# A change to a kernel

A Trainium2 kernel in raw Bass. Each change is traced through the code before it is run; then its result is given, and at the end why.

## The inputs

From the reference program:

~~~python
D_MODEL = 1024
BATCH = 1
SEQ = 1024
DEPTH = 2
N_META = 16
GRID_W = 64
N_MIXERS = 3
RMS_EPS = 1e-6
NA_HEADS = 16
NA_HEAD_DIM = D_MODEL // NA_HEADS
WIN_H = 8
WIN_W = 16
COL_QBLOCK = WIN_W
COL_KBLOCK = 2 * WIN_W
GQA_Q_HEADS = 16
GQA_KV_HEADS = 4
GQA_HEAD_DIM = D_MODEL // GQA_Q_HEADS
Q_BLOCK = 128
ROPE_THETA = 10000.0
ML_HEADS = 4
ML_QK_DIM = D_MODEL // (2 * ML_HEADS)
ML_V_DIM = D_MODEL // ML_HEADS
ML_CHUNK = 64
FFN_RAW = -(-8 * D_MODEL // 3)
FFN_HIDDEN = -(-FFN_RAW // 256) * 256
kernel_name = 'hybrid_natten_gqa_mlstm_encoder'
_drawn_inputs = setup_inputs
def setup_inputs(seed: int = 0) -> dict:
    key = jax.random.key(seed)
    ks = jax.random.split(key, 24)
    f32 = jnp.float32
    n_a = len(range(0, DEPTH, N_MIXERS))
    n_b = len(range(1, DEPTH, N_MIXERS))
    n_c = len(range(2, DEPTH, N_MIXERS))
    def w(k, shape, fan_in):
        return jax.random.normal(k, shape, f32) * (fan_in ** -0.5)
    def gain(k, shape):
        return 1.0 + 0.05 * jax.random.normal(k, shape, f32)
    gqa_cols = (GQA_Q_HEADS + 2 * GQA_KV_HEADS) * GQA_HEAD_DIM
    ml_cols = 2 * ML_HEADS * ML_QK_DIM + 2 * ML_HEADS * ML_V_DIM + 4 * ML_HEADS
    ib = 0.1 * jax.random.normal(ks[15], (n_c, 2, ML_HEADS), f32)
    fb = jnp.linspace(3.0, 6.0, ML_HEADS, dtype=f32) + 0.1 * jax.random.normal(ks[16], (n_c, 2, ML_HEADS), f32)
    c_gate_bias = jnp.stack([ib[:, 0], fb[:, 0], ib[:, 1], fb[:, 1]], axis=1)
    return {
        'x': jax.random.normal(ks[0], (BATCH, SEQ, D_MODEL), f32),
        'meta_tokens': jax.random.normal(ks[1], (N_META, D_MODEL), f32),
        'norm_mix': gain(ks[2], (DEPTH, D_MODEL)),
        'norm_ffn': gain(ks[3], (DEPTH, D_MODEL)),
        'norm_final': gain(ks[4], (D_MODEL,)),
        'a_w_qkv': w(ks[5], (n_a, D_MODEL, 3 * D_MODEL), D_MODEL),
        'a_rel_bias': 0.5 * jax.random.normal(ks[6], (n_a, NA_HEADS, 2 * WIN_H - 1, 2 * WIN_W - 1), f32),
        'a_meta_bias': 0.1 * jax.random.normal(ks[7], (n_a, NA_HEADS, N_META), f32),
        'a_w_o': w(ks[8], (n_a, D_MODEL, D_MODEL), D_MODEL),
        'b_w_qkv': w(ks[9], (n_b, D_MODEL, gqa_cols), D_MODEL),
        'b_q_norm': gain(ks[10], (n_b, GQA_HEAD_DIM)),
        'b_k_norm': gain(ks[11], (n_b, GQA_HEAD_DIM)),
        'b_w_o': w(ks[12], (n_b, D_MODEL, D_MODEL), D_MODEL),
        'c_w_in': w(ks[13], (n_c, D_MODEL, ml_cols), D_MODEL),
        'c_gate_bias': c_gate_bias,
        'c_out_norm': gain(ks[14], (n_c, ML_HEADS * ML_V_DIM)),
        'c_w_o': w(ks[17], (n_c, ML_HEADS * ML_V_DIM, D_MODEL), ML_HEADS * ML_V_DIM),
        'ffn_w1': w(ks[18], (DEPTH, D_MODEL, FFN_HIDDEN), D_MODEL),
        'ffn_w3': w(ks[19], (DEPTH, D_MODEL, FFN_HIDDEN), D_MODEL),
        'ffn_w2': w(ks[20], (DEPTH, FFN_HIDDEN, D_MODEL), FFN_HIDDEN),
    }
def setup_inputs(seed=0):
    import zlib
    import numpy as np
    out = dict(_drawn_inputs(seed))
    spreads = {}
    factors = {'norm_mix': 3.271, 'a_meta_bias': 8.0, 'b_q_norm': 8.0, 'b_k_norm': 8.0}
    for name, (base, spread) in spreads.items():
        noise = np.random.default_rng([zlib.crc32(name.encode()), seed]).standard_normal(out[name].shape)
        drawn = base * np.exp(spread * noise) if base else spread * noise
        out[name] = __import__('jax').numpy.asarray(drawn.astype(out[name].dtype))
    for name, factor in factors.items():
        out[name] = (out[name] * factor).astype(out[name].dtype)
    return out
~~~

## The kernel

This version passes the check below. Parts that the changes do not touch are left out, as marked.

~~~python
from contextlib import ExitStack
import numpy as np
import concourse.bass as bass
from concourse import mybir
from concourse.alu_op_type import AluOpType as ALU
F32 = mybir.dt.float32
F32R = mybir.dt.float32r
BF16 = mybir.dt.bfloat16
ACT = mybir.ActivationFunctionType
AX = mybir.AxisListType
P = 128
D = 1024
# ... lines 13 to 17 left out
CW = 348
TP = NB * CW
BANKS = [(NB, CW), (2, 512)]
# ... lines 21 to 28 left out
WC = 32
# ... lines 30 to 34 left out
HD = 64
# ... lines 36 to 48 left out
NG = 4
GH = NH // NG
QB = 512
NBP = GH * GRID // (2 * QB)
KT = 9
STEPS = NBP * KT
MT = GH * GRID // P
# ... lines 56 to 62 stand in the diff
H_AT = [3, 5, 7, 10, 12, 14, 16, 19, 21, 23]
L_AT = [6, 13, 16, 22, 24]
RCP_AT = [1, 3]
# ... lines 66 to 91 left out
def build(nc, A, C, out):
    es = ExitStack()
    with es:
        def sem(name):
            return es.enter_context(nc.semaphore(name))
        def sb(name, shape, dt, stack=None):
            return (stack or es).enter_context(nc.sbuf_tensor(name, shape, dt))
# ... lines 99 to 104 left out
        PS = es.enter_context(nc.psum_tensor("PS", [P, 8, 512], F32))
        D0, D1 = 0, 3
        STAT_AT = [D1, D1, 5, D1]
        OB = (5, 3)
        wraw = sb("wraw", [P, 2, 512], F32)
        wh = sb("wh", [P, 2, 512], F32R)
# ... lines 111 to 116 stand in the diff
        gnb = sb("gnb", [P, 2], F32)
        ssx = sb("ssx", [P, 9], F32)
        ssv = sb("ssv", [P, 9], F32)
        ssy = sb("ssy", [P, 9], F32)
        sst = sb("sst", [P, 9], F32)
        with ExitStack() as st:
            sb("odd_operands", [P, QW + 2 * TW], F32R, st)
            vg = [sb("vg0", [P, KT, HD], F32, st), sb("vg1", [P, KT, HD], F32, st)]
            rcp = sb("rcp", [P, QB], F32, st)
            sb("uh_rest", [P, KC * TP - QW - 2 * TW - 2 * KT * HD - QB], F32, st)
            sb("odd_queries", [P, QW], F32R, st)
# ... lines 128 to 135 stand in the diff
            c22_ = sb("ffn0_block22", [P, 4, CW], F32, st)
            sb("uh_end", [P, 2 * TP - 4 * CW], F32, st)
            c11 = sb("ffn0_block11", [P, 4, CW], F32, st)
            sb("ul_middle", [P, 6 * TP - 4 * CW], F32, st)
            c21 = sb("ffn0_block21", [P, 4, CW], F32, st)
        uh = sb("uh", [P, KC, TP], F32R)
        ul = sb("ul", [P, KC, TP], F32R)
        with ExitStack() as st_h:
            h = sb("h", [P, KC, TP], F32, st_h)
            with ExitStack() as st:
# ... lines 146 to 148 left out
            with ExitStack() as st:
                with ExitStack() as st2:
                    sqf1 = sb("sqf1", [P, 2, GRID], F32, st2)
                at1 = sb("at1", [P, 2, GRID], F32, st)
                with ExitStack() as st2:
                    fin = sb("fin", [P, OUTS, D], F32, st2)
                with ExitStack() as st2:
# ... lines 156 to 163 left out
                with ExitStack() as st2:
# ... lines 165 to 169 left out
            with ExitStack() as st:
# ... lines 171 to 173 left out
                with ExitStack() as st2:
                    u30 = sb("u30", [P, CW], F32, st2)
                    c220 = sb("c220", [P, CW], F32, st2)
# ... lines 177 to 189 left out
            s1s = [ssq[:, 0:CW], ssq[:, 0:512]]
            u2s = [ssq[:, CW:2 * CW], ssq[:, 512:1024]]
# ... lines 192 to 196 left out
            def sum_part(l, t, i):
                if l:
                    return t[:, i, :, :]
                return t[:, 2:6, :].rearrange("p k t -> p (k t)")[:, 4 * CW * i:4 * CW * i + 4 * CW].rearrange(
                    "p (k c) -> p k c", c=CW)
# ... lines 202 to 212 left out
        with ExitStack() as st:
# ... lines 214 to 231 left out
        with ExitStack() as st:
            with ExitStack() as st2:
# ... lines 234 to 237 left out
            with ExitStack() as st2:
                pf = sb("pf", [P, PB, 2, QB], F32, st2)
# ... lines 240 to 242 left out
            with ExitStack() as st2:
                oh = sb("oh", [P, KC, GRID], F32R, st2)
            qc = sb("qc", [P, 2 * NG, GRID], F32, st)
            with ExitStack() as st2:
# ... lines 247 to 249 left out
            with ExitStack() as st2:
                sqw = sb("sqw", [P, 2, GRID], F32, st2)
            kvc = sb("kvc", [P, NG, TP], F32, st)
            y_gq = sb("y_gq", [P, QB], F32, st)
            epsx = sb("epsx", [P, QB], F32, st)
# ... lines 255 to 257 left out
            v_gq, r_gq = ssq[:, 0:QB], ssq[:, QB:2 * QB]
# ... lines 259 to 261 left out
            qx = [qx0[:, :], ulf[:, 0:QW]]
# ... lines 263 to 268 left out
        def raw(i):
            g, c = divmod(i, 3)
            return kvc[:, g, :] if c == 2 else qc[:, 2 * g + c, :]
# ... lines 272 to 285 left out
        s_un = sem("unit_multiplied")
# ... lines 287 to 328 left out
        U_NA, U_WO, U_FF, U_GQ = 0, [48, 300], [64, 316], 276
        G_NA, G_GQ = 1, 45
        G_WO, G_FF = [25, G_GQ], [34, G_GQ + 9]
        G_ST = [0, 33, G_GQ - 1, G_FF[1] - 1, G_FF[1] + 10]
        U_S = [U_FF[0] + 8, U_FF[1] + 8]
        U_L = [U_S[0] + OPS[0] * ITS, U_S[1] + OPS[1] * ITS]
        MADE = [0, U_GQ - U_S[0]]
# ... lines 336 to 341 left out
        w_kv = w_qkv_b[:, :, NH * HD:].rearrange("p k (s c) -> p k s c", s=2)
# ... lines 343 to 369 left out
        s_osp0 = sem("o_parts_spilled")
        s_gc = sem("gqa_consts_loaded")
# ... lines 372 to 378 stand in the diff
        s_rl = [sem("turned_chunk_even_loaded"), sem("turned_chunk_odd_loaded")]
        s_ga = sem("head_squares_summed")
# ... lines 381 to 383 left out
        s_ra = sem("rope_added")
        s_vf = sem("v_scaled")
        s_sp = sem("head_rstd_spread")
        s_mt = sem("chunk_scaled")
# ... lines 388 to 390 left out
        s_vgh = sem("gqa_v_by_key")
        s_gqh = sem("gqa_hi_made")
        s_gql = sem("gqa_lo_made")
        s_mx = sem("max_scores_done")
        s_mr = sem("max_taken")
        s_mrow = sem("max_row_spread")
        s_mset = sem("max_row_set")
# ... lines 398 to 403 left out
        s_gs1 = sem("gqa_hi_parts")
# ... lines 405 to 433 left out
        def _(sp):
            def fetch(n, slot, src):
                if not (isinstance(n, int) and n < 2):
                    sp.wait_ge(s_wrd, n - 1)
                if len(src.shape) == 4:
                    dst = wraw[:, slot, :].rearrange("p (k s c) -> p k s c", s=2, c=HD)
# ... lines 440 to 512 left out
            sp.dma_start(ident[:, :], C["ident"]).then_inc(s_id, 16)
# ... lines 514 to 524 left out
            sp.dma_start(shifted[:, 0:NH * ARR * EW].rearrange("c (h n) -> h c n", h=NH),
                         bias_table.rearrange("h (b n) -> h b n", b=1).to_broadcast([NH, CB, ARR * EW])
                         ).then_inc(s_brow, 16)
            sp.dma_start(shifted[:, NH * ARR * EW:NH * ARR * EW + 1], ident[0:CB, P - 1:P],
# ... lines 529 to 561 left out
            def turn(i):
                sp.wait_ge(s_qraw, i + 1)
                if i >= 2:
                    sp.wait_ge(s_ra, i - 1)
# ... lines 566 to 604 left out
        def _(po):
            def split(n, slot, loads, w=512):
# ... lines 607 to 609 left out
                nc.gpsimd.tensor_tensor(wh[:, slot, 0:w], wraw[:, slot, 0:w],
                                        ones[:, 0:1].to_broadcast([P, w]), ALU.mult).then_inc(s_whi, 1)
# ... lines 612 to 744 left out
            def zero_odd():
# ... lines 746 to 748 left out
                for a in range(0, QW, GRID):
                    nc.gpsimd.tensor_copy(qx[1][64:P, a:a + GRID], zero[64:P, :]).then_inc(s_z1, 1)
# ... lines 751 to 761 left out
            po.wait_ge(s_un, U_GQ + 2 * ITEMS)
# ... lines 763 to 786 left out
            def lo_part(g, part):
                par = g % 2
                po.wait_ge(s_gqh, 5 * g + (part + 1))
                if part == 0:
                    nc.gpsimd.tensor_tensor(ks[par][64:128, 0:TP], kvc[0:64, g, :],
                                            ks[par][0:64, 0:TP].bitcast(F32), ALU.subtract).then_inc(s_gql, 1)
# ... lines 793 to 796 left out
                nc.gpsimd.tensor_tensor(qx[par][0:64, GRID * hh:GRID * hh + GRID], qc[r, 2 * g + c, :],
                                        qh[par][r, GRID * hh:GRID * hh + GRID].bitcast(F32),
                                        ALU.subtract).then_inc(s_gql, 1)
            for g in range(NG):
                for s in range(STEPS):
# ... lines 802 to 809 left out
                    if s in L_AT and g + 1 < NG:
                        po.wait_ge(s_pacc, PADD * n + min(kt, PADD))
                        lo_part(g + 1, L_AT.index(s))
                        po.wait_ge(s_gql, 5 * (g + 1) + L_AT.index(s) + 1)
# ... lines 814 to 816 left out
        def _(pe):
# ... lines 818 to 840 left out
            def dense_of_new_u(n, k, need, l=0, set_=D0):
                if need:
                    pe.wait_ge(s_df, need)
                xh, xl = chunks(u_hi[k]), chunks(u_lo[k])
                unit(n, 0, set_, xh, xl, range(0, 4), True, False, l, KC * k)
                if k != 2:
                    stat(k)
                unit(n + 1, 1, set_, xh, xl, range(4, 8), False, True, l, KC * k)
                if k == 2:
                    stat(k)
# ... lines 851 to 1048 left out
            for i in range(9):
                turn_x(0, i)
                if i == 5:
                    pe.wait_ge(s_graw, 80)
                    nc.tensor.transpose(PS[:, 0, 0:5 * KC], graw[:, :], ident[0:5 * KC, 0:5 * KC]).then_inc(s_gt, 1)
# ... lines 1054 to 1056 left out
            def filler(n, c, need):
# ... lines 1058 to 1063 left out
                for ti, (w, x) in enumerate(((a, uhc), (a, ulc), (b, uhc))):
                    for bk in range(NB):
                        mm = nc.tensor.matmul(PS[:, D0 + bk, 0:width(0, bk)], w,
                                              x[c][:, bk * CW:bk * CW + width(0, bk)],
# ... lines 1068 to 1094 left out
            def probs(p, v, vfills):
                for hd in range(2):
# ... lines 1097 to 1104 left out
                    if v == 8:
                        at_ = [0]
                    elif v % 2:
                        at_ = [384, 0, 128, 256]
                    else:
                        at_ = [WC, WC + 128, WC + 256, 0]
                    for c, a in enumerate(at_):
                        mm = nc.tensor.transpose(PS[:, 3 + hd, P * c:P * c + P], pb[:, n % 4, a:a + P], ident[:, :])
                    mm.then_inc(s_tf, 1)
            def v_fill(p, f, tiles_done):
# ... lines 1115 to 1122 left out
                for c, t in enumerate(range(4 * f, min(4 * f + 4, TILES))):
                    mm = nc.tensor.transpose(PS[:, 3 + f % 2, P * c:P * c + P], vt[:, t, :], ident[:, :])
# ... lines 1125 to 1157 left out
            for p in range(NPAIR):
                for v in range(9):
                    done = iter(range(sum(FILL_AT[:v]), 24))
                    def fill():
# ... lines 1162 to 1164 left out
                        elif k in O_FILL:
# ... lines 1166 to 1174 left out
                    elif p:
# ... lines 1176 to 1198 left out
            def head_sums(i, bank):
                c = i % 3
                pe.wait_ge(s_gc, 32)
                pe.wait_ge(s_qsq, i + 1)
                for j in range(3 if c == 2 else 2):
                    mm = nc.tensor.matmul(PS[32 * j:32 * j + 32, bank, 0:NT[j]], selb[:, c, :],
                                          sqb[:, i % 2, QB * j:QB * j + NT[j]], start=True, stop=True,
                                          skip_group_check=True)
                mm.then_inc(s_ga, 1)
# ... lines 1208 to 1211 left out
            def spread_chunk(g, c):
                n = 3 * g + (c + 1) % 3
                pe.wait_ge(s_grc, g + 1)
                if n:
                    pe.wait_ge(s_mt, n)
                mm = head_rstd(g, c, 0, PS[:, 6, :])
                mm = head_rstd(g, c, 1, PS[:, 7, :])
                if c == 2:
                    mm = head_rstd(g, c, 2, PS[:, 2, QB - NT[2]:QB])
                mm.then_inc(s_sp, 1)
            def qkv_item(i):
                g, c = divmod(i, 3)
# ... lines 1224 to 1229 stand in the diff
                    if part == 1:
                        if i > 1:
                            pe.wait_ge(s_va, taken(i - 2))
                        else:
                            pe.wait_ge(s_df, G_GQ)
                        done = 3 * max(g - 1, 0) if c < 2 else 3 * g - 1
                        if g and done:
                            pe.wait_ge(s_mt, done)
                        head_sums(i - 1, 6)
                    if g and c and part >= 2:
                        pe.wait_ge(s_va, taken(i - 1))
                        if c == 1:
# ... lines 1242 to 1259 stand in the diff
                mm.then_inc(s_mx, 1)
# ... lines 1261 to 1267 stand in the diff
            def p_sums(n):
                pe.wait_ge(s_dacc, DADD * (n + 1))
                pe.wait_ge(s_mset, 2 * min(n + 2, NBP * NG))
                for e in range(2):
                    nc.tensor.matmul(PS[64 * e:64 * e + 64, 4, :], ones[:, 0:HD], accd[:, e, :],
                                     start=True, stop=True).then_inc(s_sum, 1)
# ... lines 1274 to 1284 stand in the diff
                if n == 0:
                    if kt == 7:
                        pe.wait_ge(s_grc, NG)
                        pe.wait_ge(s_va, taken(ITEMS - 1))
                        head_rstd(last, 2, 2, PS[:, 3, 0:NT[2]]).then_inc(s_sp, 1)
                    return
                if kt in (6, 8):
                    half = (kt - 6) // 2
                    pe.wait_ge(s_gob, 2 * n)
                    if half:
                        pe.wait_ge(s_mt, 3 * last + 2 * n)
                    head_rstd(last, n - 1, half, PS[:, OB[(n - 1) % 2], :]).then_inc(s_sp, 1)
            def scores(s, e):
                n, kt = divmod(s, KT)
                g, bp = divmod(n, NBP)
                par = g % 2
                c, half = divmod(bp, 2)
# ... lines 1302 to 1307 stand in the diff
                    mm = nc.tensor.matmul(PS[:, 6 + e, :], k[:, P * kt:P * kt + P], q[:, q0:q0 + QB],
                                          start=(i == 0), stop=(i == 1))
                mm.then_inc(s_sc, 1)
            def p_v(s):
# ... lines 1312 to 1316 left out
                if kt == 0 and 1 <= n <= 4:
                    pe.wait_ge(s_mt, 3 * (NG - 1) + 2 * n - 1)
                for e in range(2):
# ... lines 1320 to 1345 stand in the diff
                last = n == NBP * NG - 1
                if bp == 0 and kt == 0:
                    pe.wait_ge(s_vgh, 3 * g + 3)
# ... lines 1349 to 1353 left out
                if kt == ROW_AT[0] + 1 and bp in V_AT and g + 1 < NG:
                    pe.wait_ge(s_mset, 2 * n + 3)
                    v_by_key(g + 1, V_AT.index(bp))
# ... lines 1357 to 1359 left out
                if bp == NBP - 1 and kt == 0 and not last:
                    pe.wait_ge(s_gql, 5 * g + 10)
                    pe.wait_ge(s_gqh, 5 * g + 10)
                if kt < BT and not last:
                    tile_max(n + 1, kt)
                if n < 4:
                    late_spread(n, kt)
                if kt == ROW_AT[0] and not last:
                    if n:
                        pe.wait_ge(s_grcp, 2 * n)
                    max_row(n + 1, 0)
                if kt == ROW_AT[1] and not last:
                    pe.wait_ge(s_mset, 2 * n + 3)
                    if bp in V_AT and g + 1 < NG:
                        pe.wait_ge(s_vgh, 3 * g + (4 + V_AT.index(bp)))
                    max_row(n + 1, 1)
# ... lines 1376 to 1386 left out
            for i in range(8):
# ... lines 1388 to 1392 left out
                for f in range(2):
                    for c in range(4):
                        mm = nc.tensor.transpose(PS[:, F_BANK[i % 4][f], P * c:P * c + P],
                                                 hg[:, 4 * f + c, tile_tokens(i)], ident[:, :])
                    mm.then_inc(s_ft, 1)
        @block.scalar
        def _(act):
            def squares(k, m, buf, sem_, need):
# ... lines 1401 to 1407 left out
                if k == 4:
                    nc.scalar.activation(hg[:, m, :], h[:, m, 0:GRID], ACT.Copy,
                                         scale=gains[:, 4, m:m + 1]).then_inc(s_hg, 1)
                if k < 4:
                    if k == 2 and m >= 6:
                        act.wait_ge(s_un, U_GQ)
                    nc.scalar.activation(u_hi[k][:, m, 0:t], h[:, m, 0:t], ACT.Copy,
# ... lines 1415 to 1419 left out
            def ffn(l):
# ... lines 1421 to 1426 left out
                def block_hi(i):
                    b11_, b12_, b21_, b22_ = blocks[l]
                    nc.scalar.activation(t_hi[l][i], (b11_, b22_, b12_, b21_)[i], ACT.Copy).then_inc(s_tbh, 1)
                def hi(n, o, r):
                    act.wait_ge(s_un, n + (o - ring))
                    nc.scalar.activation(whr[l][(o + 1) % ring], rb[l][r], ACT.Copy).then_inc(s_xhi, 1)
# ... lines 1433 to 1436 left out
                def snap(n, o, q):
                    act.wait_ge(s_un, n + o)
                    nc.scalar.activation(s1s[l], PS[:, QBANK[l][q][0], 0:cw], ACT.Copy).then_inc(s_snap, 1)
                def g_hi(b, c, g):
                    act.wait_ge(s_gm, c)
                    nc.scalar.activation(g2h[l][g][:, b, tok], at[l][:, b, tok], ACT.Copy).then_inc(s_gh, 1)
# ... lines 1443 to 1472 left out
                for k in range(KC):
                    for e in range(2):
                        dst = ((b11_, b12_), (b21_, b22_))[k // 4][e]
                        nc.scalar.activation(dst[:, k % 4, :], h[:, k, cw * e:cw * e + cw], ACT.Copy,
# ... lines 1477 to 1579 left out
            def x_squares(f, i):
# ... lines 1581 to 1585 left out
                elif i < 8:
# ... lines 1587 to 1589 left out
            def first_hi(m):
                nc.scalar.activation(uh[:, m, :], h[:, m, :], ACT.Copy,
# ... lines 1592 to 1598 left out
            for i in (4, 6, 7):
                act.wait_ge(s_xt, 10 + i)
                nc.scalar.activation(x_rows(i), PS[:, 4 + (9 + i) % 4, :].rearrange(
                    "p (k r c) -> p k r c", c=HR, r=ROWS), ACT.Copy).then_inc(s_xca, 1)
# ... lines 1603 to 1616 left out
            def key_order(p):
# ... lines 1618 to 1622 left out
                nc.scalar.activation(grid, ssq[:, 0:GRID].rearrange("p (j r c) -> p r j c", j=NJ, c=CB),
                                     ACT.Copy).then_inc(s_kn, 1)
                for row in (0, ROWS + 1):
                    for c0 in (8, 32):
                        nc.scalar.activation(kp[:, COLS * row + c0:COLS * row + c0 + META],
                                             ssq[:, GRID:T], ACT.Copy).then_inc(s_kn, 1)
# ... lines 1629 to 1635 left out
            def t_copy(p, v, hd):
                n = TILES * p + 2 * v + hd
                act.wait_ge(s_tf, n + 1)
                if v == 8:
                    act.wait_ge(s_pv, 5 * p)
                    nc.scalar.activation(pm[:, hd, :], PS[:, 3 + hd, 0:P], ACT.Copy).then_inc(s_th, 1)
# ... lines 1642 to 1645 left out
                elif p:
                    act.wait_ge(s_pv, 5 * (p - 1) + j + 3)
                nc.scalar.activation(pt[:, j % 2, hd, :, P * x:P * x + P],
                                     PS[:, 3 + hd, :].rearrange("p (c n) -> p c n", n=P), ACT.Copy).then_inc(s_th, 1)
            def o_copy(p, i):
# ... lines 1651 to 1655 left out
                nc.scalar.activation(dst[:, 512 * i:512 * i + n], PS[:, 5, 0:n], ACT.Copy).then_inc(s_ob, 1)
# ... lines 1657 to 1661 left out
            def v_copy3(p, f):
# ... lines 1663 to 1665 left out
                nc.scalar.activation(vx[:, 4 * f:4 * f + n, :], PS[:, 3, 0:P * n].rearrange("p (t d) -> p t d", t=n),
                                     ACT.Copy).then_inc(s_vca, 1)
# ... lines 1668 to 1703 left out
            def take_raw(i):
# ... lines 1705 to 1708 left out
                set_ = D1 if i % 2 else D0
                act.wait_ge(s_un, U_GQ + 2 * i + 2)
                nc.scalar.activation(banks(raw(i)[:, 0:n], l), PS[:, set_:set_ + nb, 0:cw], ACT.Copy,
# ... lines 1712 to 1714 left out
                nc.scalar.activation(banks(sqb[:, i % 2, 0:n], l), PS[:, set_:set_ + nb, 0:cw],
                                     ACT.Square).then_inc(s_qsq, 1)
# ... lines 1717 to 1720 left out
                nc.scalar.activation(y_gq[0:96, :], v_gq[0:96, :], ACT.Sqrt).then_inc(s_gsr, 1)
            def set_max(n, e):
                g, bp = divmod(n, NBP)
# ... lines 1724 to 1730 stand in the diff
                    nc.scalar.activation(ks[par][0:64, 0:TP], kvc[0:64, g, :], ACT.Copy).then_inc(s_gqh, 1)
                elif n == 1:
                    nc.scalar.activation(kx[par][0:64, 0:T], kvc[0:64, g, 0:T], ACT.Copy).then_inc(s_gs1, 1)
                else:
                    hh, half = divmod(n - 2, 2)
                    c, e = divmod(hh, 2)
                    if hh % 2 == 0 and half == 0:
                        act.wait_ge(s_mt, final(g, c))
                    q = slice(64 * half, 64 * half + 64)
                    nc.scalar.activation(qh[par][q, GRID * hh:GRID * hh + GRID], qc[64 * e:64 * e + 64, 2 * g + c, :],
                                         ACT.Copy).then_inc(s_gs1 if half == 0 else s_gqh, 1)
            def v_copy(g, par, f):
                act.wait_ge(s_vt, 3 * g + f + 1)
                n = min(4, KT - 4 * f)
                w = P if n == 4 else META
# ... lines 1746 to 1752 stand in the diff
                c, half = divmod(bp, 2)
                cols = slice(QB * half + a, QB * half + a + w)
                return nc.scalar.activation(oh[:, 2 * g + c, cols], ob2[:, c, cols], ACT.Copy)
# ... lines 1756 to 1769 left out
            for i in range(ITEMS):
# ... lines 1771 to 1777 left out
                if i == 4:
                    for n in range(2):
                        hi_part(0, 0, n)
# ... lines 1781 to 1799 stand in the diff
                exp(s, 1)
                if s == 1:
                    head_root(NG - 1)
                if kt in ROW_AT and n < NBP * NG - 1:
                    set_max(n + 1, ROW_AT.index(kt))
                if g + 1 < NG:
                    if at_ in H_AT:
                        hi_part(g + 1, (g + 1) % 2, H_AT.index(at_))
                    if kt == ROW_AT[0] + 1 and bp in V_AT:
                        v_copy(g + 1, (g + 1) % 2, V_AT.index(bp))
                if kt == O_HI_AT and n:
                    act.wait_ge(s_gob, 2 * n)
                    o_hi(n - 1, 0, QB).then_inc(s_goh, 1)
            for part in range(2):
                act.wait_ge(s_gob, 2 * (NBP * NG - 1) + part + 1)
                o_hi(NBP * NG - 1, part * QB // 2, QB // 2).then_inc(s_goh, 1)
# ... lines 1816 to 1821 left out
            for i in range(8):
# ... lines 1823 to 1825 left out
                nc.scalar.activation(fin[:, i % OUTS, 0:512], PS[:, F_BANK[i % 4][0], :], ACT.Copy,
                                     scale=ssv[:, i:i + 1]).then_inc(s_fca, 1)
        @block.vector
        def _(dve):
# ... lines 1830 to 1857 left out
            def rsqrt(k, buf):
# ... lines 1859 to 1863 left out
                if k == 2:
                    dve.wait_ge(s_df, G_GQ)
                    for j in range(3):
                        rows = slice(32 * j, 32 * j + 32)
                        nc.vector.tensor_scalar(epsx[rows, 0:NT[j]], rstd[rows, QB * j:QB * j + NT[j]], EPS, None,
# ... lines 1869 to 1872 left out
            def add_to_h(m, set_, need_sem, need, l):
# ... lines 1874 to 1876 left out
                nc.vector.tensor_tensor(hm, PS[:, set_:set_ + nb, 0:cw], hm, ALU.add).then_inc(s_df, 1)
            def ffn(l):
# ... lines 1879 to 1892 left out
                def taken(b, set_):
                    tt(banks(a_[:, b, tok], l), PS[:, set_:set_ + nb, 0:cw], banks(rstd[:, tok], l), ALU.mult, s_df)
                def gated(b, c, set_):
                    dve.wait_ge(s_sr, k0 + c)
                    tt(banks(a_[:, b, tok], l), PS[:, set_:set_ + nb, 0:cw], banks(a_[:, b, tok], l), ALU.mult, s_gm)
# ... lines 1898 to 1954 left out
                def down(m, set_, sem_, need, done):
# ... lines 1956 to 1983 left out
                with dve.Fori(0, ITS) as i:
                    n = nops * i + us
                    at_ = (3, 5) if l else (D0, D1)
# ... lines 1987 to 1990 left out
                    down(0, at_[0], *unit_sem(n, op(l, 0, 8), 4 * i, 0), s_ha)
                    gate_row(0, 2 * i + 4)
                    for m in range(1, KC):
                        down(m, at_[m % 2], *unit_sem(n, op(l, 0, 8), 4 * i, m), s_ha)
# ... lines 1995 to 1997 left out
                at_ = (D0, D1) if l else (2, 5)
# ... lines 1999 to 2006 left out
                down(0, at_[0], *unit_sem(n, op(l, 1, 15), 4 * i, 0), s_ha)
                g_lo(0, 2 * i + 4, 1)
                for m in range(1, KC):
                    down(m, at_[m % 2], *unit_sem(n, op(l, 1, 15), 4 * i, m), s_ha)
                for m in range(KC):
                    down(m, at_[m % 2], *unit_sem(n, op(l, 1, 19), 4 * i + 4, m), s_df)
# ... lines 2013 to 2031 left out
            nc.vector.memset(PS[:, :, width(0, 2):CW], 0.0).then_inc(s_pad, 1)
# ... lines 2033 to 2081 left out
            nc.vector.tensor_copy(rstd[:, GRID:TP], PS[:, D0 + 2, CW:CW + TP - GRID]).then_inc(s_df, 1)
# ... lines 2083 to 2090 left out
            def take_k(p):
                dve.wait_ge(s_un, 6 * p + 4)
                dve.wait_ge(s_kn, 5 * p)
                set_ = D0 if p else D1
# ... lines 2095 to 2139 left out
            for cls, at_ in ((0, 8), (1, 0)):
                nc.vector.tensor_scalar(mbn[:, :, cls, at_:at_ + META],
# ... lines 2142 to 2172 left out
            nc.vector.tensor_scalar(gnb[:, 0:1], gnb[:, 0:1], HD ** -0.5, None, ALU.mult).then_inc(s_gnb, 1)
# ... lines 2174 to 2178 left out
            def zero_even():
                nc.vector.memset(y_gq[:, :], 0.0).then_inc(s_z0, 1)
                dve.wait_ge(s_z0, 1)
                for a in range(0, QW, QB):
                    nc.vector.tensor_copy(qx[0][64:P, a:a + QB], y_gq[64:P, :]).then_inc(s_z0, 1)
# ... lines 2184 to 2189 left out
                for a, n in ((0, QB), (QB, QB), (GRID, META)):
                    nc.vector.tensor_scalar(kx[0][64:65, a:a + n], y_gq[64:65, 0:n], 1.0, None,
                                            ALU.add).then_inc(s_z0, 1)
            def take_sums(i, bank):
# ... lines 2194 to 2197 left out
                nc.vector.scalar_tensor_tensor(v_gq[0:64, :], PS[0:64, bank, :], 1.0 / HD,
                                               epsx[0:64, :] if c == 0 else v_gq[0:64, :], op0=ALU.mult,
                                               op1=ALU.add).then_inc(s_va, 1)
                if c == 2:
                    nc.vector.scalar_tensor_tensor(v_gq[64:96, 0:NT[2]], PS[64:96, bank, 0:NT[2]], 1.0 / HD,
                                                   epsx[64:96, 0:NT[2]], op0=ALU.mult,
                                                   op1=ALU.add).then_inc(s_va, 1)
            def head_rsqrt(g, step):
# ... lines 2206 to 2215 left out
                elif step == 2:
                    nc.vector.tensor_tensor(v, v, y, ALU.mult).then_inc(s_cn, 1)
                elif step == 3:
# ... lines 2219 to 2222 left out
            def rope(i):
                kv = i % 3 == 2
                q, n = (slice(0, 64), TP) if kv else (slice(0, P), GRID)
                turned[i % 2] += 16 * ROTS[i % 3]
                dve.wait_ge(s_rl[i % 2], turned[i % 2])
                if i == 0:
                    dve.wait_ge(s_rope, 32)
                a, b = raw(i)[q, 0:n], arot[q, i % 2, 0:n]
                nc.vector.tensor_tensor(b, b, sinb[q, 0:n], ALU.mult).then_inc(s_ro, 1)
                nc.vector.tensor_tensor(a, a, cosb[q, 0:n], ALU.mult).then_inc(s_ro, 1)
                dve.wait_ge(s_ro, 2 * i + 2)
                nc.vector.tensor_tensor(a, a, b, ALU.add).then_inc(s_ra, 1)
            def scale_v(g):
                dve.wait_ge(s_qraw, 3 * g + 3)
                nc.vector.tensor_tensor(kvc[64:P, g, :], kvc[64:P, g, :], rstd[64:P, :], ALU.mult).then_inc(s_vf, 1)
            def scale_chunk(g, c):
                dve.wait_ge(s_sp, 3 * g + (c + 1) % 3 + 1)
                dve.wait_ge(s_ra, 3 * g + c + 1)
                q = slice(0, 64) if c == 2 else slice(0, P)
                a = raw(3 * g + c)[q, 0:GRID].rearrange("p (b n) -> p b n", b=2)
                if c < 2:
                    nc.vector.tensor_tensor(a, a, PS[q, 6:8, :], ALU.mult).then_inc(s_mt, 1)
# ... lines 2245 to 2247 left out
                nc.vector.tensor_tensor(kvc[q, g, GRID:TP], kvc[q, g, GRID:TP],
                                        PS[q, 2, QB - NT[2]:QB], ALU.mult).then_inc(s_mt, 1)
            def scale_late(n, half):
                last = NG - 1
                if n == 0:
                    dve.wait_ge(s_sp, 3 * last + 1)
                    dve.wait_ge(s_ra, ITEMS)
                    nc.vector.tensor_tensor(kvc[0:64, last, GRID:TP], kvc[0:64, last, GRID:TP],
                                            PS[0:64, 3, 0:NT[2]], ALU.mult).then_inc(s_mt, 1)
# ... lines 2257 to 2259 left out
                a = raw(3 * last + n - 1)[q, QB * half:QB * half + QB]
                nc.vector.tensor_tensor(a, a, PS[q, OB[(n - 1) % 2], :], ALU.mult).then_inc(s_mt, 1)
            def lo_part(part):
                dve.wait_ge(s_gqh, part + 1)
                if part == 0:
                    nc.vector.tensor_tensor(ks[0][64:128, 0:TP], kvc[0:64, 0, :],
                                            ks[0][0:64, 0:TP].bitcast(F32), ALU.subtract).then_inc(s_gql, 1)
                    return
                hh = part - 1
                c, e = divmod(hh, 2)
                r = slice(64 * e, 64 * e + 64)
# ... lines 2271 to 2276 stand in the diff
                if i == 1:
                    zero_even()
# ... lines 2279 to 2286 stand in the diff
                    scale_v(g - 1)
# ... lines 2288 to 2301 stand in the diff
                if n:
                    dve.wait_ge(s_sum, 2 * n)
                nc.vector.tensor_tensor(accd[:, :, :], pf[:, (first + KT - 3) % PB, :, :],
# ... lines 2305 to 2313 left out
            def invert_sums(n, part):
                cols = slice(part * QB // 2, part * QB // 2 + QB // 2)
                dve.wait_ge(s_sum, 2 * (n + 1))
                nc.vector.reciprocal(rcp[:, cols], PS[:, 4, cols]).then_inc(s_grcp, 1)
            def o_part(n, part):
                g, bp = divmod(n, NBP)
                c, half = divmod(bp, 2)
                cols = slice(part * QB // 2, part * QB // 2 + QB // 2)
                a = QB * half + cols.start
                dve.wait_ge(s_gpv, 2 * KT * (n + 1))
                if bp == 0:
                    dve.wait_ge(s_osp, 16 * g)
# ... lines 2326 to 2334 stand in the diff
                        take_max(n + 1, kt)
# ... lines 2336 to 2341 stand in the diff
                            scale_late(0, 0)
                            scale_v(NG - 1)
# ... lines 2344 to 2353 left out
            for part in range(2):
                invert_sums(NBP * NG - 1, part)
                o_part(NBP * NG - 1, part)
            for part in range(2):
                cols = slice(QB + part * QB // 2, QB + (part + 1) * QB // 2)
                dve.wait_ge(s_goh, NBP * NG + part)
# ... lines 2360 to 2374 left out
def tables():
# ... lines 2376 to 2393 left out
    sec = HD // 2
    freqs = (1.0 / (np.float32(10000.0) ** (np.arange(0, sec, 2, dtype=np.float32) / np.float32(sec)))).astype(np.float32)
    d = np.arange(P) % HD
# ... lines 2397 to 2405 left out
    return {
        "ident": np.eye(P, dtype=np.float32),
# ... lines 2408 to 2430 left out
~~~

## The check

Each version is built for the chip and then run in the instruction-level simulator with its race detector on. The run must end, and the outputs must be finite and agree with the reference within bounds. A version can fail by a data race, a semaphore race, a deadlock, NaN or inf, wrong values, a read of memory that it has not written, or a refusal by the build. The simulator fills memory that was never written with NaN and refuses most reads of bytes that still belong to an earlier tile.

## Change 1, to the kernel above

~~~diff
--- before.py
+++ after.py
@@ -56,7 +56,9 @@
 BT = MT // NBP
 QW = GH * GRID
 ITEMS = 3 * NG
-L0_AT = [7, 7, 8, 8, 8]
+L0_AT = [5, 8, 8, 10, 10]
+MAX0_AT = {7: ((1, 0), (2, 1)), 8: ((1, 2), (2, 3), (3, 4)), 11: ((1, 5), (2, 6), (3, 7))}
+MAX0_SET = {7: 0, 8: 3, 11: 0}
 NT = [QB, QB, TP - GRID]
 ROTS = [8, 8, 4]
 V_AT = [1, 2, 3]
@@ -111,6 +113,9 @@
         wl = sb("wl", [P, 2, 512], F32R)
         rstd = sb("rstd", [P, TP], F32)
         ssq = sb("ssq", [P, TP], F32)
+        nmx = sb("nmx", [P, BT], F32R)
+        with ExitStack() as st:
+            ident_r = sb("ident_r", [P, P], F32R, st)
         ident = sb("ident", [P, P], F32)
         ones = sb("ones", [P, P], F32)
         gains = sb("gains", [P, 5, KC], F32)
@@ -128,8 +133,6 @@
             accp = sb("accp", [P, 2, QB], F32, st)
             accd = sb("accd", [P, 2, QB], F32, st)
             ob2 = sb("ob2", [P, 2, GRID], F32, st)
-            ident_r = sb("ident_r", [P, P], F32R, st)
-            nmx = sb("nmx", [P, BT], F32R, st)
         with ExitStack() as st:
             c12 = sb("ffn0_block12", [P, 4, CW], F32, st)
             sb("uh_middle", [P, 6 * TP - 4 * CW], F32, st)
@@ -372,7 +375,6 @@
         s_z0 = sem("even_operands_cleared")
         s_z1 = sem("odd_operands_cleared")
         s_vg = sem("last_v_tile_cleared")
-        s_idr = sem("rounded_ident_made")
         s_vx = sem("eps_of_tokens_made")
         s_qraw = sem("raw_qkv_taken")
         s_qsq = sem("raw_qkv_squared")
@@ -1224,6 +1226,8 @@
                 set_ = D1 if i % 2 else D0
                 if i > 1:
                     pe.wait_ge(s_qsq, i - 1)
+                if i in (8, 9):
+                    pe.wait_ge(s_mr, (2, 5)[i - 8])
                 for part in range(4):
                     unit(U_GQ + 2 * i + part // 2, part // 2, set_, uhc, ulc, range(2 * part, 2 * part + 2),
                          part == 0, part == 3, 0 if c == 2 else 1, done=part % 2 == 1, mixed=True)
@@ -1242,18 +1246,20 @@
                             spread_chunk(g - 1, 2 if part == 2 else 0)
                         elif part == 2:
                             spread_chunk(g - 1, 1)
-            dense_of_new_u(U_GQ, 2, G_GQ - 2, 1)
-            for i in range(1, ITEMS):
-                qkv_item(i)
+                    for at_, tile in MAX0_AT.get(i, ()):
+                        if at_ == part:
+                            if part == 1:
+                                pe.wait_ge(s_qsq, i)
+                                pe.wait_ge(s_gqh, 5)
+                                pe.wait_ge(s_gs1, 5)
+                                pe.wait_ge(s_gql, 1)
+                            tile_max(0, tile, MAX0_SET[i])
             def tile_max(n, i, set_=0):
                 g, bp = divmod(n, NBP)
                 par = g % 2
                 c, half = divmod(bp, 2)
                 q0 = GRID * (2 * c + i // 4) + QB * half + P * (i % 4)
-                if n:
-                    pe.wait_ge(s_mr, BT * n + i)
-                elif i >= 2:
-                    pe.wait_ge(s_mr, i - 1)
+                pe.wait_ge(s_mr, BT * n + i)
                 for j, k0 in enumerate((0, CW, T - CW)):
                     mm = nc.tensor.matmul(PS[:, set_ + j, 0:CW], qh[par][:, q0:q0 + P],
                                           ks[par][:, k0:k0 + CW], start=True, stop=True)
@@ -1261,7 +1267,7 @@
             def max_row(n, e):
                 pe.wait_ge(s_mr, BT * n + 4 * (e + 1))
                 for i in range(4):
-                    mm = nc.tensor.matmul(PS[:, 4, P * i:P * i + P],
+                    mm = nc.tensor.matmul(PS[:, 4 if n else 6 + e, P * i:P * i + P],
                                           nmx[:, 4 * e + i:4 * e + i + 1].to_broadcast([P, P]),
                                           ident_r[:, :], start=True, stop=True)
                 mm.then_inc(s_mrow, 1)
@@ -1274,11 +1280,11 @@
             def v_by_key(g, f):
                 pe.wait_ge(s_mt, final(g, 2))
                 pe.wait_ge(s_vf, g + 1)
-                if g or f:
+                if g:
                     pe.wait_ge(s_vgh, 3 * g + f)
                 for i, t in enumerate(range(4 * f, min(4 * f + 4, KT))):
                     w = P if t < KT - 1 else META
-                    mm = nc.tensor.transpose(PS[0:w, 4, P * i:P * i + P], kvc[:, g, P * t:P * t + w], ident[:, :])
+                    mm = nc.tensor.transpose(PS[0:w, 4 if g else f, P * i:P * i + P], kvc[:, g, P * t:P * t + w], ident[:, :])
                 mm.then_inc(s_vt, 1)
             def late_spread(n, kt):
                 last = NG - 1
@@ -1302,6 +1308,8 @@
                 q0 = GRID * (2 * c + e) + QB * half
                 if s:
                     pe.wait_ge(s_gex, 2 * s - 1 + e)
+                else:
+                    pe.wait_ge(s_mset, e + 1)
                 for i, (k, q) in enumerate(((ks[par], qh[par]), (kx[par], qx[par]))):
                     if kt == 0 and i:
                         pe.wait_ge(s_mset, 2 * n + e + 1)
@@ -1320,26 +1328,17 @@
                     nc.tensor.matmul(PS[64 * e:64 * e + 64, OB[n % 2], :], vg[par][:, kt, :],
                                      pf[:, s % PB, e, :], start=(kt == 0), stop=(kt == KT - 1),
                                      skip_group_check=True).then_inc(s_gpv, 1)
+            dense_of_new_u(U_GQ, 2, G_GQ - 2, 1)
+            for i in range(1, ITEMS):
+                qkv_item(i)
+            pe.wait_ge(s_mt, 3 * (NG - 1))
+            max_row(0, 0)
+            max_row(0, 1)
+            for f in range(3):
+                v_by_key(0, f)
+            head_sums(ITEMS - 1, 3)
             pe.wait_ge(s_z0, 17)
             pe.wait_ge(s_gql, 5)
-            pe.wait_ge(s_gqh, 5)
-            pe.wait_ge(s_gs1, 5)
-            pe.wait_ge(s_qsq, ITEMS - 1)
-            for i in range(BT):
-                if i == 1:
-                    pe.wait_ge(s_qsq, ITEMS)
-                    pe.wait_ge(s_mt, 3 * (NG - 1))
-                tile_max(0, i, 5 * (i % 2))
-                if 1 <= i <= 3:
-                    v_by_key(0, i - 1)
-                if i == 1:
-                    head_sums(ITEMS - 1, 3)
-                if i == 4:
-                    pe.wait_ge(s_idr, 1)
-                    pe.wait_ge(s_vgh, 3)
-                    max_row(0, 0)
-            pe.wait_ge(s_mset, 1)
-            max_row(0, 1)
             for s in range(NG * STEPS):
                 n, kt = divmod(s, KT)
                 g, bp = divmod(n, NBP)
@@ -1724,7 +1723,7 @@
                 c, half = divmod(bp, 2)
                 q0 = GRID * (2 * c + e) + QB * half
                 act.wait_ge(s_mrow, 2 * n + e + 1)
-                nc.scalar.activation(qx[g % 2][64:65, q0:q0 + QB], PS[64:65, 4, :], ACT.Copy).then_inc(s_mset, 1)
+                nc.scalar.activation(qx[g % 2][64:65, q0:q0 + QB], PS[64:65, 4 if n else 6 + e, :], ACT.Copy).then_inc(s_mset, 1)
             def hi_part(g, par, n):
                 if n == 0:
                     act.wait_ge(s_mt, final(g, 2))
@@ -1746,7 +1745,7 @@
                 if n < 4:
                     act.wait_ge(s_vg, 2)
                 nc.scalar.activation(vg[par][0:w, 4 * f:4 * f + n, :],
-                                     PS[0:w, 4, 0:P * n].rearrange("p (t d) -> p t d", t=n)[:, :, HD:P],
+                                     PS[0:w, 4 if g else f, 0:P * n].rearrange("p (t d) -> p t d", t=n)[:, :, HD:P],
                                      ACT.Copy).then_inc(s_vgh, 1)
             def o_hi(n, a, w):
                 g, bp = divmod(n, NBP)
@@ -1781,19 +1780,19 @@
                 if i in (5, 6):
                     for n in range(4 * i - 18, 4 * i - 14):
                         hi_part(0, 0, n)
-            for f in range(3):
-                v_copy(0, 0, f)
             act.wait_ge(s_z0, 17)
             set_max(0, 0)
             set_max(0, 1)
+            for f in range(3):
+                v_copy(0, 0, f)
             for s in range(NG * STEPS):
                 n, kt = divmod(s, KT)
                 g, bp = divmod(n, NBP)
                 at_ = s % STEPS
                 if s == 0:
                     act.wait_ge(s_ga, ITEMS)
-                if s == 2:
-                    act.wait_ge(s_ra, ITEMS)
+                if s in (2, 3):
+                    act.wait_ge(s_ra, ITEMS - 3 + s)
                 if at_ == 3 and g == 0:
                     act.wait_ge(s_z1, 11)
                 exp(s, 0)
@@ -2271,6 +2270,12 @@
                 nc.vector.tensor_tensor(qx[0][0:64, GRID * hh:GRID * hh + GRID], qc[r, c, :],
                                         qh[0][r, GRID * hh:GRID * hh + GRID].bitcast(F32),
                                         ALU.subtract).then_inc(s_gql, 1)
+            def take_max(n, i, set_=0):
+                dve.wait_ge(s_mx, BT * n + i + 1)
+                if n:
+                    dve.wait_ge(s_mrow, 2 * n)
+                nc.vector.tensor_reduce(nmx[:, i:i + 1], PS[:, set_:set_ + 3, 0:CW], AX.XY, ALU.max,
+                                        negate=True).then_inc(s_mr, 1)
             for i in range(1, ITEMS):
                 g, c = divmod(i, 3)
                 take_sums(i - 1, 6)
@@ -2279,8 +2284,13 @@
                 if c == 0:
                     for step in range(5):
                         head_rsqrt(g - 1, step)
+                maxima = [tile for _, tile in MAX0_AT.get(i, ())]
+                if maxima:
+                    take_max(0, maxima[0], MAX0_SET[i])
                 if g and c:
                     scale_chunk(g - 1, 2 if c == 1 else 1)
+                for tile in maxima[1:]:
+                    take_max(0, tile, MAX0_SET[i])
                 rope(i - 1)
                 if g and c == 1:
                     scale_chunk(g - 1, 0)
@@ -2288,14 +2298,6 @@
                 for part in range(5):
                     if L0_AT[part] == i:
                         lo_part(part)
-            dve.wait_ge(s_un, U_GQ + 2 * ITEMS)
-            nc.vector.tensor_copy(ident_r[:, :], ident[:, :]).then_inc(s_idr, 1)
-            def take_max(n, i, set_=0):
-                dve.wait_ge(s_mx, BT * n + i + 1)
-                if n:
-                    dve.wait_ge(s_mrow, 2 * n)
-                nc.vector.tensor_reduce(nmx[:, i:i + 1], PS[:, set_:set_ + 3, 0:CW], AX.XY, ALU.max,
-                                        negate=True).then_inc(s_mr, 1)
             def sum_last_full(n):
                 first = KT * n
                 dve.wait_ge(s_gex, 2 * (first + KT - 1))
@@ -2326,9 +2328,6 @@
                 dve.wait_ge(s_grcp, 2 * n + part + 1)
                 nc.vector.tensor_tensor(ob2[:, c, a:a + QB // 2], PS[:, OB[n % 2], cols], rcp[:, cols],
                                         ALU.mult).then_inc(s_gob, 1)
-            for i in range(BT):
-                take_max(0, i, 5 * (i % 2))
-            rope(ITEMS - 1)
             for n in range(NBP * NG):
                 for kt in range(KT):
                     if kt < BT and n + 1 < NBP * NG:
@@ -2336,6 +2335,8 @@
                     if n == 0:
                         if kt == 0:
                             take_sums(ITEMS - 1, 3)
+                        if kt == 1:
+                            rope(ITEMS - 1)
                         if 2 <= kt <= 6:
                             head_rsqrt(NG - 1, kt - 2)
                         if kt == 7:
~~~

### Trace

1. Hunks in order.
- Constants: `L0_AT` becomes `[5, 8, 8, 10, 10]`. `MAX0_AT` and `MAX0_SET` place the eight first maxima inside items 7, 8 and 11.
- SBUF: `nmx` becomes permanent (8 × 4 = 32 bytes). `ident_r` is opened in a closed stack just before `ident`. Both leave the `uh`/`ul` overlay, and `s_idr` goes.
- PE: `qkv_item` waits `s_mr` at items 8 and 9 and issues `tile_max(0, ...)`. `max_row(0, e)` uses bank `6 + e`, `v_by_key(0, f)` bank `f`. `scores(0, e)` waits `s_mset`. The old prologue is replaced.
- ACT: `set_max` and `v_copy` follow the new banks, `set_max` goes first, and the `s_ra` waits split over steps 2 and 3.
- DVE: `take_max` moves into the item loop, `rope(ITEMS - 1)` moves to `kt == 1`, and the `s_un` wait and the `ident_r` copy go.

2. Does the operand of tile 0 exist at item 7? ACT runs `hi_part` n = 0, 1 at i = 4, n = 2..5 at i = 5, n = 6..9 at i = 6. `s_gqh` gets n = 0, 3, 5, 7, 9, which is 5. `s_gs1` gets n = 1, 2, 4, 6, 8, which is 5. `lo_part(0)` at DVE i = 5 gives `s_gql` 1 after `s_gqh` 1. PE waits exactly 5, 5 and 1, so `qh[0]` and both halves of `ks[0]` are complete.

3. Is there a cycle over `s_mr`? Item 7 issues tiles 0 and 1, item 8 tiles 2, 3, 4, item 11 tiles 5, 6, 7. Tile i waits `s_mr >= i`. DVE at item 7 runs `take_sums(6)`, tile 0, `scale_chunk(1, 2)`, tile 1, `rope(6)`, `scale_chunk(1, 0)`, `scale_v(1)`. The first scale needs `s_sp` 4 from part 2 of PE, which does not wait for tile 1. At item 8 tile 4 waits `s_mr` 4, behind `scale_chunk(1, 1)`, whose spread is issued in part 2 before tile 3. Item 8 starts after `s_mr` 2 and item 9 after 5. Item 11 has the same shape as item 8. No cycle appears.

4. Are the GEMM sets free? Item 7 writes set 3, so tiles go to banks 0..2; `pe.wait_ge(s_qsq, i)` = 7 covers item 6's last ACT read. Item 8 uses set 0 and its tiles banks 3..5 after `s_qsq` 8. Item 11 uses set 3 and its tiles banks 0..2 after `s_qsq` 11. Item data are safe.

5. Does another user share bank 2 during item 7? Here g = 2, c = 1. In part 2, `spread_chunk(g - 1, 2 if part == 2 else 0)` calls `spread_chunk(1, 2)`, which runs `mm = head_rstd(g, c, 2, PS[:, 2, QB - NT[2]:QB])`. With `NT[2]` = 1044 - 1024 = 20 that is bank 2, columns 492..511. Tile 0, issued at the end of part 1, is read by `nc.vector.tensor_reduce(nmx[:, i:i + 1], PS[:, set_:set_ + 3, 0:CW], ...)`, banks 0..2, columns 0..347. The bytes differ, the bank and the quadrants do not.

6. What orders the spread's write after tile 0's reduction? PE passes `s_va >= taken(6)`, `s_grc >= 2` and `s_mt >= 3`. `take_sums(6)` precedes `take_max(0, 0)` on DVE; the reciprocals of group 1 come at DVE item 6; the third `s_mt` is from group 0. None implies `s_mr >= 1`. That wait stands in `tile_max(0, 1)`, after the spread. The part-2 `unit` puts time between the two, but its printed arguments carry no semaphore of the reduction. The body of `head_rstd` is left out; its calls show no maximum as argument.

7. The opposite direction in the same item: tile 1 follows the spread in part 2 and waits only `s_mr >= 1`. Its third matmul writes bank 2, columns 0..347. DVE, after tile 0's reduction, runs `scale_chunk(1, 2)`, which ends with `PS[q, 2, QB - NT[2]:QB]` on partitions 0..63. The `s_mt` that marks this read is waited for by `spread_chunk(1, 0)` in part 3, too late for tile 1. So a PE write and a DVE read of bank 2 in quadrants 0 and 1 are unordered. The Trainium skill's PSUM page says two engines on one bank and quadrant collide even at disjoint columns, and that the hardware does not stall.

8. Did the earlier form have this pair? Its maxima came after all items, and item 7 wrote only set 3, so bank 2 held only the tail. Item 8 writes bank 2 after `spread_chunk(1, 0)` has waited `s_mt >= 4`. That ordering now comes after tile 1. Items 8 and 11 spread only chunk 1, in banks 6 and 7, and item 10 has no maxima, so only item 7 is exposed.

9. `ident_r` is no longer written under its own name. The stack that opens it closes before `ident` is allocated with the same [P, P] 4-byte shape, so it lies on `ident`'s bytes, loaded by the DMA with `s_id`. PE has long read `ident` for transposes. Ones and zeros need no rounding. Whether the build wants a rounding producer for an F32R operand is not shown; this stays a smaller risk.

10. New prologue: `s_mt >= 9` covers DVE's reads of banks 6 and 7 before `max_row(0, e)`. `s_mr >= 8` in `max_row(0, 1)` covers banks 0..2 before `v_by_key(0, f)`. `head_sums(11, 3)` waits `s_qsq` 12. `scores(0, e)` waits `s_mset` e + 1 before overwriting bank `6 + e`. `tile_max(1, 0)` stands after the `s_vgh` 3 wait, so ACT is done with bank 0. `take_max(1, 0)` waits `s_mrow` 2 before it rewrites `nmx`.

11. `rope(11)` at `kt == 1` gates `exp(3)` through `s_ra` 12, and `exp(2)` waits `s_ra` 11. PE needs no exp beyond the preceding step to issue tile 1 of n = 1, so no cycle. The overlay of `pf` and `arot` is left out; two 4 KiB halves in step with slots 2 and 3 would fit. The removed `s_un` wait guarded the DVE copy into the overlay, which is gone; the later `accd` write follows exps.

12. Ranking: the bank-2 pair in item 7 comes first and follows from printed waits. It moves no wrong bytes by itself, so the failure depends on the detector judging by bank, or on the two accesses meeting in time. The `ident_r` overlay and the `pf` overlay are weaker. The forecast is a PSUM bank conflict between PE and DVE, with real room for a pass.

Verdict before the run: it fails with a data race (chance of passing: 46 in 100).

### Result

The version failed with a data race.

~~~text
PsumBankConflict: PSUM bank conflict (core 0): PE WRITE(PS) and the earlier DVE READ(PS) both use PSUM bank 2, partitions 0-31, and nothing orders them: the earlier instruction is DVE instruction #1298 and engine PE is only synchronized with DVE instructions through #1297.
Prior Instruction I-18077 : DVE TensorReduce wait:S[max_scores_done]>=1 out=[dt.float32r@nmx_set:[[8, 128], [1, 1]]] in=[dt.float32@PS_set:[[4096, 128], [512, 3], [1, 348]]] op=AluOpType.max axis=AxisListType.XY negate=True  update:S[max_taken]++1
Current Instruction I-9318 :  PE Matmult out=[dt.float32@PS_set+1516:[[4096, 128], [1, 20]]] in=[dt.float32@ssq_set+67328:[[1044, 32], [1, 20]], dt.float32@bcb_set+24832:[[384, 32], [1, 128]]] start_tensor_calc=True stop_tensor_calc=True tile_size=(32, 128) tile_position=(64, 0)  update:S[head_rstd_spread]++1
~~~

## Trying a fix

Steps 5 and 6 found it: DVE #1298, with `max_scores_done` >= 1, is tile 0's reduction over banks 0..2. PE's 20-column matmul is the `spread_chunk(1, 2)` tail in bank 2. Nothing requires `s_mr` 1. Step 7's reverse pair needs `s_mt` 4 before tile 1.

~~~diff
--- before.py
+++ after.py
@@ -1244,4 +1244,6 @@
                         pe.wait_ge(s_va, taken(i - 1))
                         if c == 1:
+                            if i == 7 and part == 2:
+                                pe.wait_ge(s_mr, 1)
                             spread_chunk(g - 1, 2 if part == 2 else 0)
                         elif part == 2:
@@ -1254,4 +1256,6 @@
                                 pe.wait_ge(s_gs1, 5)
                                 pe.wait_ge(s_gql, 1)
+                            if i == 7 and part == 2:
+                                pe.wait_ge(s_mt, 4)
                             tile_max(0, tile, MAX0_SET[i])
             def tile_max(n, i, set_=0):
~~~

Both directions on bank 2 become ordered. DVE reduces tile 0 before `scale_chunk(1, 2)`, and that scale needs only the spread issued before tile 1, so neither wait closes a cycle. The count 4 rests on one `s_mt` per chunk, which the spread's own waits imply. The remaining risk is a second fault that the first one hid, chiefly the left-out `pf` and `arot` overlay after the move of `rope(11)`. A pass is more likely than not. Chance of passing: 77 in 100.

The patched version read memory that it had not written, or went out of bounds.

~~~text
RuntimeError: Attempt to read data for sbuf tensor ident_r (id: 12) accessed memory that's potentially conflicting with
  - ident (line 100, 
~~~

### A second try, on top of the first

The first fault is gone: no bank conflict is reported, and a second fault that it hid now shows. The message, which is cut after "line 100,", refuses a read of `ident_r` because those bytes conflict with `ident`. The change opens `ident_r` in a stack that closes before `ident` is allocated, and it deletes the DVE copy with `s_idr`, so nothing writes `ident_r` under its own name. The only printed reader is the matmul in `max_row`, first reached by `max_row(0, 0)` after item 11. A repair has to read a tensor that was written. A separate permanent `ident_r` would need 512 more bytes and a copy. `ident` is already loaded and used by PE, so `max_row` can read it directly. It is F32, so `nmx` becomes F32 as well, keeping its 32 bytes, and the two operands agree. `set_max` still writes the row into `qx`, an F32R tensor.

~~~diff
--- before.py
+++ after.py
@@ -114,7 +114,5 @@
         rstd = sb("rstd", [P, TP], F32)
         ssq = sb("ssq", [P, TP], F32)
-        nmx = sb("nmx", [P, BT], F32R)
-        with ExitStack() as st:
-            ident_r = sb("ident_r", [P, P], F32R, st)
+        nmx = sb("nmx", [P, BT], F32)
         ident = sb("ident", [P, P], F32)
         ones = sb("ones", [P, P], F32)
@@ -1274,5 +1272,5 @@
                     mm = nc.tensor.matmul(PS[:, 4 if n else 6 + e, P * i:P * i + P],
                                           nmx[:, 4 * e + i:4 * e + i + 1].to_broadcast([P, P]),
-                                          ident_r[:, :], start=True, stop=True)
+                                          ident[:, :], start=True, stop=True)
                 mm.then_inc(s_mrow, 1)
             def p_sums(n):
~~~

`ident` is written by its DMA and has been read by PE transposes since the start, so the refused read disappears. The plain F32 form is the one `p_sums` already uses, no count changes, and no address should move. The product of a maximum with one or zero stays exact enough for a row maximum. New risks are a build rule for an F32 stationary operand with a zero step and a left-out user of `ident_r`; the `pf` and `arot` overlay is still untested. Chance of passing: 73 in 100.

The patched version passed the check.

The pass confirms both tries together; neither wait was tested alone, and the version was not run on a chip. It cures both faults and gives up item 7's overlap of spread and reduction, plus the F32R form of `max_row`. The second try still reads the bytes that `ident_r` lay on, now under the name `ident` and as F32. It satisfies the check's rule on memory, and nothing printed shows that a chip would have read wrong values there. The count 4 leans on left-out lines of `scale_chunk`. The first try's "needs only the spread" is false: `dve.wait_ge(s_ra, 3 * g + c + 1)` also asks for 6, met by `rope(5)` one item earlier.

## Why change 1 failed

The deciding rule, in the message and on the skill's PSUM page, is bank and quadrant, not bytes. In the original kernel the maxima followed all items, so no reduction stood beside item 7's spread.

The second fault falls under the check's rule on memory: a tensor is read under a name whose bytes belong to another tensor, and equal shape and fitting values do not help. Before the change a DVE copy wrote `ident_r` in the overlay, and `s_idr` held PE until it was done.

On a chip, overlapping accesses raise `PSUM_COLLISION`, and the reader mostly gets wrong data. Whether these two meet in time was not run.

The trace in hindsight. The forecast named the right fault. Steps 5 and 6 decided it: the shared bank 2, and no wait reaching tile 0's reduction.

One loose statement, in step 12: "It moves no wrong bytes by itself" holds only while the two accesses do not meet in time, a condition which the same sentence half states. The PSUM page says colliding readers mostly get wrong data even at disjoint columns, so an overlap could harm the maxima.

Step 7's second pair follows from the code but is in no message. The patched version orders it by the wait for `s_mt` 4.

Step 9 saw that `ident_r` lies on `ident`'s bytes, but called it "a smaller risk" and weighed only the rounding. The check refused the read itself, so the change would have failed without the bank conflict too. Step 12's "real room for a pass" was therefore too generous. Step 11 rested on left-out overlay lines, and the passing run showed no fault there; step 6 rested on the unseen body of `head_rstd`.

To carry over. When work is moved earlier among PE items, list every other PSUM write in those items by bank and quadrant, including short tails at a bank's far columns, and check that PE's waits cover the moved reader before each. Check the other direction too: before each moved PSUM write, PE's waits must cover every earlier reader of its banks and quadrants on another engine. When a copy is dropped, read the source tensor under its own name.
